# A change to a kernel

A Trainium2 kernel in raw Bass. Each change is traced through the code before it is run; then its result is given, and at the end why.

## The inputs

From the reference program:

~~~python
D_MODEL = 1024
BATCH = 1
SEQ = 512
DEPTH = 1
DA_HEADS = 8
DA_HEAD_DIM = 64
DA_V_DIM = 2 * DA_HEAD_DIM
DA_QK_WIDTH = DA_HEADS * 2 * DA_HEAD_DIM
DA_V_WIDTH = DA_HEADS * DA_V_DIM
DA_Q_BLOCK = 128
SSD_D_INNER = 2 * D_MODEL
SSD_HEAD_DIM = 64
SSD_HEADS = SSD_D_INNER // SSD_HEAD_DIM
SSD_GROUPS = 4
SSD_HEADS_PER_GROUP = SSD_HEADS // SSD_GROUPS
SSD_D_STATE = 128
SSD_BC_WIDTH = SSD_GROUPS * SSD_D_STATE
SSD_XBC_WIDTH = SSD_D_INNER + 2 * SSD_BC_WIDTH
SSD_CONV = 4
SSD_CHUNK = 256
DT_MIN = 0.001
DT_MAX = 0.1
N_BRANCHES = 2
IN_SPLITS = (DA_QK_WIDTH, DA_QK_WIDTH, DA_V_WIDTH, SSD_D_INNER, SSD_XBC_WIDTH, SSD_HEADS, N_BRANCHES * D_MODEL)
IN_WIDTH = sum(IN_SPLITS)
PEER_N_KEYS = 128
PEER_N_EXPERTS = PEER_N_KEYS * PEER_N_KEYS
PEER_HEADS = 8
PEER_TOPK = 16
PEER_QUERY_DIM = 256
PEER_HALF_DIM = PEER_QUERY_DIM // 2
PEER_TOKEN_BLOCK = 512
ALPHA = (2 * DEPTH) ** 0.25
BETA = (8 * DEPTH) ** -0.25
EPS = 1e-5
DEPTH_2 = 2
CHUNK = 64
N_MIXERS = 2
NEG = -1e30
def setup_inputs(seed=0):
    out = dict(first_inputs(seed))
    for name, value in second_inputs(seed + 1).items():
        if name != "x":
            out[name + "_2"] = value
    return out
def setup_inputs(seed=0):
    import zlib
    import numpy as np
    out = dict(_drawn_inputs(seed))
    spreads = {}
    factors = {'b_ada': 5.397,
     'conv_b': 8.0,
     'd_skip': 8.0,
     'ssd_norm_w': 6.539,
     'lambda_q1': 5.484,
     'lambda_k1': 8.0,
     'lambda_q2': 8.0,
     'lambda_k2': 8.0,
     'da_subln_w': 7.525,
     'rw_w2_2': 8.0,
     'rw_a0_2': 8.0,
     'rw_k_k_2': 8.0,
     'rw_k_a_2': 8.0,
     'rw_gn_w_2': 8.0,
     'rw_gn_b_2': 23.952,
     'ml_conv_b_2': 8.0,
     'ml_b_i_2': 64.0,
     'ml_hn_w_2': 8.0}
    for name, (base, spread) in spreads.items():
        noise = np.random.default_rng([zlib.crc32(name.encode()), seed]).standard_normal(out[name].shape)
        drawn = base * np.exp(spread * noise) if base else spread * noise
        out[name] = jnp.asarray(drawn.astype(out[name].dtype))
    for name, factor in factors.items():
        out[name] = (out[name] * factor).astype(out[name].dtype)
    return out
~~~

## The kernel

This version passes the check below. Parts that the changes do not touch are left out, as marked.

~~~python
from contextlib import ExitStack
import numpy as np
import concourse.bass as bass
from concourse import mybir
ALU = mybir.AluOpType
ACT = mybir.ActivationFunctionType
AX_X = mybir.AxisListType.X
F32 = mybir.dt.float32
F32R = mybir.dt.float32r
I32 = mybir.dt.int32
U32 = mybir.dt.uint32
P = 128
S = 512
# ... lines 14 to 57 left out
    def sb(self, name, shape, dt=F32):
        return self.ctx.enter_context(self.nc.sbuf_tensor(f"{self.name}_{name}", shape, dt))
# ... lines 60 to 86 left out
        last = nc.tensor.matmul(out, w[:, k], x[:, k], start=(k == 0), stop=(k == n - 1))
# ... lines 88 to 92 left out
        last = nc.tensor.matmul(out, w[1][:, k], x[0][:, k], start=False, stop=(k == n - 1))
# ... lines 94 to 101 left out
        act_s, silu_done, stepped, summed, biased, piece_scaled, piece_added, masked = (ph.sem(n) for n in (
            "act", "silu_done", "stepped", "summed", "biased", "piece_scaled", "piece_added", "masked"))
# ... lines 104 to 234 left out
HALF = ADA_CHUNK // 2
# ... lines 236 to 248 left out
        last = nc.tensor.matmul(out[:, n:n + 1], part[:, n * P:(n + 1) * P], C.ones[:, 0:1], start=True, stop=True)
# ... lines 250 to 260 left out
    at = 48 * layer
# ... lines 262 to 277 left out
        at = slice(tb * P, (tb + 1) * P)
# ... lines 279 to 290 left out
        self.order = order
        self.index = {(name, j): n for n, (name, j, _) in enumerate(order)}
        self.who = {(name, j): w for name, j, w in order}
        self.place, counts = {}, {}
# ... lines 295 to 312 left out
    first = sum(counts[:i])
    return list(range(first, first + counts[i]))
def branch_rounds():
    order = [("dt", 0, "v")]
    def add(n, *steps):
        order.extend((name, n, who) for name, who in steps)
    for i in range(BR_SLOTS + 1):
        p, cur = i - 1, i < BR_SLOTS
# ... lines 321 to 373 left out
    R = Rounds(branch_rounds())
# ... lines 375 to 391 left out
        chain_s = ph.sem("chain")
# ... lines 393 to 410 left out
        mx, nb, sums, rec = (ph.sb(n, [P, 8]) for n in ("mx", "nb", "sums", "rec"))
# ... lines 412 to 415 left out
        bank = ph.ps("bank", [P, BANKS, S])
        gacc = ph.ps("gacc", [P, S])
        flat = C.H[:].rearrange("p a n -> p (a n)")
        ea, at = flat[:, 0:20 * P], flat[:, 20 * P:30 * P]
        t0, t1, dt, cum, one = (yo[0:32, 0], yo[0:32, 1], yo[0:32, 2], yo[0:32, 3], sqb[0:32])
        def of(name, n):
            return bank[:, R.index[name, n] % BANKS]
# ... lines 423 to 498 left out
                def result(name, n):
                    pe.wait_ge(kept_s if R.who[name, n] == "s" else kept_v, R.place[name, n])
# ... lines 501 to 670 left out
                def keep(name, n, dst, func=ACT.Copy, part=slice(None), **kw):
                    act.wait_ge(rounds, R.index[name, n] + 1)
                    nc.scalar.activation(dst, of(name, n)[:, part], func, **kw).then_inc(kept_s, 1)
# ... lines 674 to 829 left out
                def read(name, n):
                    dve.wait_ge(rounds, R.index[name, n] + 1)
                    return of(name, n)
                def kept(ins, name, n):
                    ins.then_inc(kept_v, 1)
                    dve.wait_ge(kept_v, R.place[name, n])
# ... lines 836 to 891 left out
                def output_inverse(p):
                    dve.wait_ge(kept_s, R.place["os", p])
                    nc.vector.reciprocal(small[:, 1], small[:, 0]).then_inc(o_inv, 1)
# ... lines 895 to 975 left out
    for sb in range(TB):
        last = nc.vector.tensor_scalar(e[:, cb_slice(sb)], rows[:, sb * P:S], col(sb), 0.0, ALU.subtract, ALU.min)
# ... lines 978 to 982 left out
def mix_phase(nc, io, C, late):
    W = MIX_TILES
    T = len(W)
    BANKS, SLOTS, STAGE, RING, PARTS, LAG = 5, 2, 4, 3, 4, 3
# ... lines 987 to 1012 left out
        bank = ph.ps("bank", [P, BANKS, S])
# ... lines 1014 to 1018 left out
        def of(kind, i):
            return bank[:, number(kind, i) % BANKS]
# ... lines 1021 to 1219 left out
        x_high, x_low, w_high, w_low, projected, kept, squared, added, summed = (ph.sem(n) for n in (
            "x_high", "x_low", "w_high", "w_low", "projected", "kept", "squared", "added", "summed"))
# ... lines 1222 to 1224 left out
        sq, total = ph.sb("sq", [P, 2, S]), ph.sb("total", [P, S])
# ... lines 1226 to 1307 left out
HEADS_PEER, TOPK = 8, 16
# ... lines 1309 to 1320 left out
SCORE_TILES = 144
GATE_BLOCK = 32
GROUP = 4
# ... lines 1324 to 1330 left out
FIRST_DOTS, HEAD_DOTS, LAST_DOTS = 8, 12, 4
# ... lines 1332 to 1338 left out
    first = FIRST_DOTS + HEAD_DOTS * (i - 2)
# ... lines 1340 to 1375 left out
def peer_phase(nc, io, C):
    SLOTS, BANKS, LOADS = 4, 2, 3
# ... lines 1378 to 1383 left out
    GATE_CUT = BLOCKS // GATE_PARTS
# ... lines 1385 to 1402 left out
        chain_s, tabled = ph.sem("chain"), ph.sem("tabled")
# ... lines 1404 to 1418 left out
        index = ph.sb("index", [P, TB, 2, TOPK], U32)
# ... lines 1420 to 1422 left out
        place = ph.sb("place", [P, 3, TB, TOPK], U32)
# ... lines 1424 to 1428 left out
        first, second = ph.sb("first", [P, 2 * GROUP, P]), ph.sb("second", [P, 2 * GROUP, P])
# ... lines 1430 to 1440 left out
        sq = words[:, 0:4 * S].rearrange("p (r n) -> p r n", n=S)
# ... lines 1442 to 2030 left out
CHUNK = 64
CHUNKS = S // CHUNK
# ... lines 2033 to 2036 left out
DOWN_PARTS = [(0, 8), (8, 8), (16, 6)]
FF_UNITS = UP_TILES + len(DOWN_PARTS) * KT
def swiglu_phase(nc, io, C, layer):
    with Phase(nc, f"ff{layer}") as ph:
        BANKS, SLOTS = 4, 2
# ... lines 2042 to 2058 left out
        row, sq, total, tmp = prod[:, 0], act_sb, prod[:, 0], C.H
# ... lines 2060 to 2279 left out
def rwkv_project_phase(nc, io, C, rkv, wl, al, gl, gl2):
    TILES, SLOTS, BANKS, STAGE, RING = 24, 2, 4, 4, 12
# ... lines 2282 to 2286 left out
    with Phase(nc, "rwproj") as ph:
# ... lines 2288 to 2290 left out
        (small_loaded, diff_s, small_mixed, small_done, mixed, x_high, x_low, freed, w_high, w_low, projected, kept) = (
            ph.sem(n) for n in ("small_loaded", "diff", "small_mixed", "small_done", "mixed", "x_high", "x_low", "freed",
                                "w_high", "w_low", "projected", "kept"))
# ... lines 2294 to 2310 left out
        with ph.block() as block:
# ... lines 2312 to 2436 left out
            def _(act):
# ... lines 2438 to 2468 left out
                for t in range(TILES):
# ... lines 2470 to 2476 left out
                    nc.scalar.activation(rkv[:, t], acc[:, t % BANKS], ACT.Copy).then_inc(kept, 1)
                    if m == 1 and n < 2:
                        for k in range(RING - KT):
                            high(KT * (n + 1) + k)
# ... lines 2481 to 2521 stand in the diff
    for name, j, _ in order:
        size = 2 if name in RW_PAIRED else 1
# ... lines 2524 to 2526 left out
        first[name, j] = at
# ... lines 2528 to 2532 left out
def rwkv_heads_phase(nc, io, C, rkv, wl, al, gl, gl2):
    R = Rounds(rwkv_order())
    FIRST, OWNERS = rwkv_banks(R.order)
    HALVES = (slice(0, 64), slice(64, 128))
# ... lines 2537 to 2546 stand in the diff
        T = {n: ph.sb(n, [P, 2, S]) for n in ("sgw", "a", "sq", "cum", "ce", "dc", "kk", "k2", "ka", "bt", "bon", "AT",
                                              "akt", "x", "y", "q", "bhm", "khm", "vtm", "ht")}
        SAME = {"kt": "sgw", "arb": "a", "rt": "cum", "at": "ce", "kh": "dc", "ark": "kk", "atm": "k2", "bh": "ka",
                "ft": "AT", "m1": "akt", "st": "akt", "p": "x", "qm": "q"}
        T.update({n: T[m] for n, m in SAME.items()})
        gate = ph.sb("gate", [P, 3, S])
        lev = ph.sb("lev", [P, 2, S])
        wc = ph.sb("wc", [P, 2, CHUNKS])
        norm, inv = ph.sb("norm", [P, 2, 2, 8]), ph.sb("inv", [P, 2, 2, 8])
        eps = ph.sb("eps", [P, 1])
        strict64, ident64 = ph.sb("strict64", [P, CHUNK]), ph.sb("ident64", [P, CHUNK])
# ... lines 2558 to 2564 stand in the diff
        def buf(name, j):
            return T[name][:, j % 2]
        def chunked(x):
            return x.rearrange("p (c t) -> p c t", t=CHUNK)
        def halves(x):
            return x.rearrange("p (r n) -> p r n", r=2)
        def blocks(x):
            return x.rearrange("p (r m t) -> p r m t", r=2, t=CHUNK)
        def by_parity(x):
            return x.rearrange("p (m b t) -> p b m t", b=2, t=CHUNK)
        def rows_of(name, h, c):
            return c % 2 if name in BY_TIME or name in BY_TIME_TURNED else h
        def columns_of(name, h, c):
# ... lines 2578 to 2583 left out
            else:
                at = c * CHUNK
# ... lines 2586 to 2593 stand in the diff
            return rkv[:, 8 + j]
        def v_of(j):
            return rkv[:, 16 + j]
        def of(name, j):
            at = FIRST[name, j]
            return bank[:, at:at + 2, 0:HALF] if name in RW_PAIRED else bank[:, at]
        def like(name, x):
            return halves(x) if name in RW_PAIRED else x
        def blocks_of(x):
            return x.rearrange("p r (m t) -> p r m t", t=CHUNK)
        def wide(m):
            return m.unsqueeze(1).broadcast_to([P, CHUNKS, CHUNK])
        def wide_blocks(m):
            return m.unsqueeze(1).unsqueeze(1).broadcast_to([P, 2, CHUNKS // 2, CHUNK])
        with ph.block() as block:
# ... lines 2609 to 2615 left out
            def _(pe):
                issued = iter(R.order)
                def result(name, j):
                    pe.wait_ge(kept_s if R.who[name, j] == "s" else kept_v, R.place[name, j])
                def begin(name, j):
# ... lines 2621 to 2624 left out
                def paired(first, rows, out_half, c):
                    at = (c // 2) * CHUNK
                    return bank[HALVES[out_half], first + rows, at:at + CHUNK]
                def product_of(name, j, left, right):
# ... lines 2629 to 2641 left out
                def turn_heads(name, j, src):
# ... lines 2643 to 2648 left out
                def lora(name, j):
# ... lines 2650 to 2657 left out
                def head_sums(name, j, src):
# ... lines 2659 to 2663 left out
                def block_sums(name, j, src):
                    nc.tensor.matmul(bank[:, begin(name, j)], C.ones_bd[:], src, start=True, stop=True).then_inc(rounds, 1)
                def inputs_of_state(j, c):
                    for h in range(2):
                        out = gy[HALVES[h], c % 2, 0:CHUNK]
                        nc.tensor.matmul(out, piece("bhm", j, h, c), piece("qm", j, h, c), start=True, stop=False)
                        last = nc.tensor.matmul(out, piece("khm", j, h, c), piece("vtm", j, h, c), start=False,
                                                stop=(c == 0))
                    last.then_inc(g_ready if c == 0 else given, 1)
                def chain(j, c):
# ... lines 2674 to 2680 stand in the diff
                    if c == 1:
                        result("ft", j)
                    pe.wait_ge(states, 7 * j + c)
                    pe.wait_ge(given, 6 * j + c)
                    for h in range(2):
                        last = nc.tensor.matmul(gy[HALVES[h], c % 2, 0:CHUNK], piece("ft", j, h, c),
                                                piece("st", j, h, c), start=False, stop=True)
                    last.then_inc(chained, 1)
# ... lines 2689 to 2720 stand in the diff
                    result(f"x{n}", i)
                    out = bank[:, begin(f"y{n}", i)]
# ... lines 2723 to 2726 left out
                def grow(i, n):
                    result(f"q{n}", i)
# ... lines 2729 to 2835 stand in the diff
                    act.wait_ge(rounds, R.index[name, j] + 1)
                    src = of(name, j) if part is None else of(name, j)[:, part]
                    nc.scalar.activation(like(name, dst), src, func, **kw).then_inc(kept_s, 1)
                def square_keys(j):
                    nc.scalar.activation(buf("sq", j), k_of(j), ACT.Square, scale=C.v("k_k", j)).then_inc(squared, 1)
                def decay_rate(j):
                    keep("lw", j, buf("sgw", j), ACT.Sigmoid, bias=C.v("w0", j))
                def in_rate(j):
                    keep("la", j, buf("a", j), ACT.Sigmoid, bias=C.v("a0", j))
                def gates(j):
                    if j >= 3:
                        act.wait_ge(pair_done, j - 2)
                    keep("lg", j, gate[:, j % 3])
                def key_norms(j):
                    keep("nk", j, norm[:, 0, j % 2], ACT.Sqrt, part=slice(0, 8))
                def decay_exps(j):
                    act.wait_ge(decays, j + 1)
                    for dst, src in ((wc[:, j % 2], chunked(buf("cum", j))[:, :, CHUNK - 1]), (buf("ce", j), buf("ce", j)),
                                     (buf("dc", j), buf("dc", j))):
                        nc.scalar.activation(dst, src, ACT.Exp, scale=DECAY).then_inc(exps, 1)
                def total_exps(j):
                    cum = buf("cum", j)
# ... lines 2858 to 2866 stand in the diff
                def output_spread(j):
                    keep("va", j, norm[:, 1, j % 2], ACT.Sqrt, part=slice(0, 8), scale=1.0 / CHUNK, bias=eps[:])
                def expand(made, j, which, dst, done):
                    act.wait_ge(made, j + 1)
                    nc.scalar.activation(dst.rearrange("p (n d) -> p n d", d=CHUNK),
                                         inv[:, which, j % 2].unsqueeze(2).broadcast_to([P, 8, CHUNK]), ACT.Copy
# ... lines 2873 to 2932 stand in the diff
                    pool.wait_ge(kept_v, R.place["at", i])
# ... lines 2934 to 2940 stand in the diff
                link = Chain(dve, chain_s)
                tt = nc.vector.tensor_tensor
                stt = nc.vector.scalar_tensor_tensor
                def read(name, j):
                    dve.wait_ge(rounds, R.index[name, j] + 1)
                    return of(name, j)
                def kept(ins, name, j):
                    ins.then_inc(kept_v, 1)
                    dve.wait_ge(kept_v, R.place[name, j])
                def masked(name, j, dst, mask):
                    kept(tt(blocks(buf(dst, j)), blocks_of(read(name, j)), wide_blocks(mask), ALU.mult), name, j)
                def first_inverse(j):
# ... lines 2953 to 2955 left out
                def grown(name, j):
                    x = by_parity(buf("x", j))
                    kept(tt(x, x, blocks_of(read(name, j)), ALU.add), name, j)
                def decays_of(j):
                    dve.wait_ge(kept_s, R.place["lw", j])
                    link(nc.vector.tensor_tensor_scan(buf("cum", j), C.carry[:], buf("sgw", j), 0.0, ALU.mult, ALU.add))
                    link(tt(buf("ce", j), buf("cum", j), buf("sgw", j), ALU.subtract))
                    cum = chunked(buf("cum", j))
                    tt(chunked(buf("dc", j)), cum[:, :, CHUNK - 1:CHUNK].broadcast_to([P, CHUNKS, CHUNK]), cum,
                       ALU.subtract).then_inc(decays, 1)
                def key_inverse(j):
# ... lines 2967 to 2969 left out
                def weighted_keys(j):
                    dve.wait_ge(kept_s, R.place["la", j])
                    link(nc.vector.tensor_scalar(buf("k2", j), buf("a", j), -1.0, C.v("k_a", j), ALU.add, ALU.mult))
                    link(stt(out=buf("k2", j), in0=buf("k2", j), scalar=1.0, in1=k_of(j), op0=ALU.add, op1=ALU.mult))
# ... lines 2974 to 2979 stand in the diff
                    stt(out=buf("at", j), in0=buf("kk", j), scalar=-1.0, in1=buf("ce", j), op0=ALU.mult, op1=ALU.mult)
                    tt(buf("bt", j), buf("ka", j), buf("sgw", j), ALU.mult).then_inc(at_bt, 1)
                def bonus_factors(j):
                    stt(out=buf("sq", j), in0=r_of(j), scalar=C.v("r_k", j), in1=buf("k2", j), op0=ALU.mult,
                        op1=ALU.mult).then_inc(rk_made, 1)
                def reading_factors(j):
                    dve.wait_ge(exps, 5 * j + 5)
                    tt(buf("rt", j), r_of(j), buf("cum", j), ALU.mult).then_inc(rt_made, 1)
                def key_factors(j):
                    tt(buf("kt", j), buf("k2", j), buf("sgw", j), ALU.mult).then_inc(kt_made, 1)
                def end_factors(j):
                    tt(buf("bh", j), buf("ka", j), buf("dc", j), ALU.mult)
                    tt(buf("kh", j), buf("k2", j), buf("dc", j), ALU.mult).then_inc(bh_kh, 1)
                def first_state(j):
                    dve.wait_ge(g_ready, j + 1)
                    nc.vector.tensor_copy(buf("st", j)[:, CHUNK:2 * CHUNK], gy[:, 0, 0:CHUNK]).then_inc(states, 1)
                def next_state(j, c):
                    dve.wait_ge(chained, 6 * j + c)
                    dve.wait_ge(states, 7 * j + c)
# ... lines 2999 to 3004 stand in the diff
                def output_inverse(j):
                    dve.wait_ge(kept_s, R.place["va", j])
                    nc.vector.reciprocal(inv[:, 1, j % 2], norm[:, 1, j % 2]).then_inc(inv_v, 1)
                def output(j):
# ... lines 3009 to 3017 left out
                link(nc.vector.memset(lower64[:], 0.0))
# ... lines 3019 to 3087 stand in the diff
    tiles = []
    for i in range(ML_PAIRS):
        tiles += [("q", i), ("k", i), ("v", 2 * i), ("v", 2 * i + 1), ("g", 2 * i), ("g", 2 * i + 1)]
    return tiles + [("y", t) for t in range(KT)]
def mlstm_rounds():
    order = [("nf", 0, "v"), ("gi", 0, "s"), ("gf", 0, "s")]
    def add(n, *steps):
        order.extend((name, n, who) for name, who in steps)
    for i in range(ML_PAIRS + 1):
        p, cur = i - 1, i < ML_PAIRS
# ... lines 3098 to 3134 left out
def mlstm_phase(nc, io, C):
    R = Rounds(mlstm_rounds())
    W = mlstm_tiles()
    BANKS, SLOTS = 8, 2
    PAIRS, LAST = ML_PAIRS, ML_PAIRS - 1
# ... lines 3140 to 3150 left out
        chain_s = ph.sem("chain")
# ... lines 3152 to 3161 left out
        num, sq, frow = (ph.sb(n, [P, 2, S]) for n in ("num", "sq", "frow"))
# ... lines 3163 to 3169 left out
        bank = ph.ps("bank", [P, BANKS, S])
# ... lines 3171 to 3173 left out
        def of(name, n):
            return bank[:, R.index[name, n] % BANKS]
# ... lines 3176 to 3178 left out
        def buf(h):
            return h % 4
# ... lines 3181 to 3211 left out
                def result(name, n):
                    pe.wait_ge(kept_s if R.who[name, n] == "s" else kept_v, R.place[name, n])
# ... lines 3214 to 3361 left out
                def keep(name, n, dst, func=ACT.Copy):
                    act.wait_ge(rounds, R.index[name, n] + 1)
                    nc.scalar.activation(dst, of(name, n), func).then_inc(kept_s, 1)
# ... lines 3365 to 3658 left out
        def sb(name, shape):
            return ctx.enter_context(nc.sbuf_tensor(name, shape, F32))
# ... lines 3661 to 3671 left out
        def sb(name, shape, dt=F32):
            return ctx.enter_context(nc.sbuf_tensor(name, shape, dt))
# ... lines 3674 to 3678 left out
        self.keep, self.keep64, self.strict = sb("keep", [P, P]), sb("keep64", [P, 64]), sb("strict", [P, P])
        self.level = sb("level", [P, 6, P])
# ... lines 3681 to 3697 left out
        C = Consts(nc, ctx)
# ... lines 3699 to 3781 left out
~~~

## The check

Each version is built for the chip and then run in the instruction-level simulator with its race detector on. The run must end, and the outputs must be finite and agree with the reference within bounds. A version can fail by a data race, a semaphore race, a deadlock, NaN or inf, wrong values, a read of memory that it has not written, or a refusal by the build. The simulator fills memory that was never written with NaN and refuses most reads of bytes that still belong to an earlier tile. The race detector takes semaphore waits and drains, with what follows from them, as order. Queue order serves between TensorE's matmuls and transposes, except in the row-tile case below; on another engine it does not order a compute instruction's write after an earlier compute instruction's read, whatever the distance. It also counts as data races, when nothing orders them, two engines on one PSUM bank and 32-partition quadrant, reads included; two matmuls from different row tiles of one tiling mode into one bank and quadrant; and two Pool instructions in which different Q7 cores both read or both write the same 16 partitions, the cores being counted from each operand's start partition. A wait on an engine's compute instruction covers its earlier compute instructions. Most reads of SBUF or PSUM bytes last written under another tensor's name are refused, padding included.

## Change 1, to the kernel above

~~~diff
--- before.py
+++ after.py
@@ -2481,41 +2481,45 @@
 RW_PAIRS = KT
 RW_BANKS = 6
 RW_PAIRED = {"at", "x0", "akt", "x1", "x2", "x3", "x4", "x5", "q1", "q2", "q3", "q4", "q5", "m1", "arb", "ark", "p", "qm",
-             "ht", "ft"}
+             "ht", "ft", "yw"}
+def rwkv_rounds():
+    for i in range(-1, RW_PAIRS + 2):
+        yield i, *(0 <= j < RW_PAIRS for j in (i + 1, i, i - 1, i - 2))
 def rwkv_order():
     order = []
     def add(j, *steps):
-        order.extend((name, j, who) for name, who in steps)
-    add(0, ("lw", "s"), ("la", "s"), ("lg", "s"), ("nk", "s"), ("nb", "v"))
-    for i in range(RW_PAIRS):
-        prv, nxt = i > 0, i + 1 < RW_PAIRS
-        add(i, ("at", "v"), ("x0", "v"), ("akt", "v"), ("bhm", "s"), ("khm", "s"), ("bo", "v"), ("q1", "s"), ("y0", "s"),
-            ("vtm", "s"), ("atm", "s"), ("x1", "v"), ("m1", "s"), ("q2", "s"), ("y1", "s"))
-        if nxt:
-            add(i + 1, ("lw", "s"))
-        add(i, ("x2", "v"))
-        add(i, ("q3", "s"), ("y2", "s"))
-        if nxt:
-            add(i + 1, ("lg", "s"))
+        if 0 <= j < RW_PAIRS:
+            order.extend((name, j, who) for name, who in steps)
+    for i, *_ in rwkv_rounds():
+        n, p, o = i + 1, i - 1, i - 2
+        add(i, ("at", "v"))
+        add(p, ("x4", "v"))
+        add(n, ("nk", "s"))
+        add(i, ("x0", "v"))
+        add(n, ("lw", "s"))
+        add(p, ("q5", "s"))
+        add(o, ("vb", "v"))
+        add(p, ("y4", "s"))
+        add(n, ("lg", "s"))
+        add(p, ("x5", "v"))
+        add(i, ("y0", "s"))
+        add(p, ("y5", "s"))
+        add(i, ("q1", "s"), ("akt", "v"))
+        add(p, ("p", "s"), ("qm", "s"))
+        add(i, ("x1", "v"))
+        add(p, ("ft", "s"), ("ht", "v"), ("yw", "s"))
+        add(i, ("q2", "s"), ("y1", "s"))
+        add(n, ("la", "s"))
+        add(i, ("bhm", "s"), ("arb", "v"), ("x2", "v"))
+        add(n, ("nb", "v"))
+        add(i, ("ark", "v"), ("atm", "s"), ("y2", "s"), ("q3", "s"))
+        add(p, ("yb", "v"))
+        add(i, ("m1", "s"))
+        add(n, ("vtm", "s"))
         add(i, ("x3", "v"))
-        if nxt:
-            add(i + 1, ("la", "s"))
-        add(i, ("q4", "s"), ("y3", "s"), ("x4", "v"))
-        if prv:
-            add(i - 1, ("mu", "v"))
-        add(i, ("arb", "v"), ("q5", "s"), ("y4", "s"))
-        if nxt:
-            add(i + 1, ("nk", "s"))
-        if prv:
-            add(i - 1, ("va", "s"))
-        add(i, ("x5", "v"), ("ark", "v"), ("y5", "s"))
-        if nxt:
-            add(i + 1, ("nb", "v"))
-        add(i, ("p", "s"), ("qm", "s"))
-        if prv:
-            add(i - 1, ("vb", "v"))
-        add(i, ("ht", "v"), ("ft", "s"))
-    add(RW_PAIRS - 1, ("mu", "v"), ("va", "s"), ("vb", "v"))
+        add(p, ("mu", "v"))
+        add(i, ("q4", "s"), ("khm", "s"), ("y3", "s"), ("bo", "v"))
+        add(p, ("va", "s"))
     return order
 def rwkv_banks(order):
     first, owners, last, at = {}, {}, {}, 0
@@ -2537,10 +2541,10 @@
     HALF = S // 2
     with Phase(nc, "rw") as ph:
         names = ("out_loaded", "masks", "rounds", "kept_s", "kept_v", "squared", "exps", "decays", "inv_k", "at_bt",
-                 "kt_made", "bh_kh", "rt_made", "rk_made", "levels", "g_ready", "given", "y_within", "states", "chained", "y_ready",
-                 "y_kept", "squares", "inv_v", "rows_k", "rows_v", "pair_done")
+                 "kt_made", "bh_kh", "rt_made", "rk_made", "levels", "g_ready", "given", "states", "chained",
+                 "squares", "inv_v", "rows_k", "rows_v", "pair_done")
         (out_loaded, masks, rounds, kept_s, kept_v, squared, exps, decays, inv_k, at_bt, kt_made, bh_kh, rt_made,
-         rk_made, levels, g_ready, given, y_within, states, chained, y_ready, y_kept, squares, inv_v, rows_k, rows_v, pair_done) = (
+         rk_made, levels, g_ready, given, states, chained, squares, inv_v, rows_k, rows_v, pair_done) = (
             ph.sem(n) for n in names)
         chain_s = ph.sem("chain")
         w2, a2, g2, g2b = lora_weights(C)
@@ -2558,7 +2562,6 @@
         level64, lower64 = ph.sb("level64", [P, 6, CHUNK]), ph.sb("lower64", [P, CHUNK])
         bank = ph.ps("bank", [P, RW_BANKS, S])
         gy = ph.ps("gy", [P, 2, S])
-        ybank = gy[:, :, HALF:S]
         BY_TIME = {"AT", "akt", "arb", "ark", "p", "qm"}
         BY_TIME_TURNED = {"x", "bhm", "khm", "vtm"}
         BY_HEAD_PARITY = {"q", "m1", "ht", "ft"}
@@ -2586,8 +2589,8 @@
             return slice(at, at + CHUNK)
         def piece(name, j, h, c):
             return T[name][HALVES[rows_of(name, h, c)], j % 2, columns_of(name, h, c)]
-        def level_piece(n, h, c):
-            return lev[HALVES[c % 2], n % 2, columns_of("AT", h, c)]
+        def level_piece(i, n, h, c):
+            return lev[HALVES[c % 2], (5 * i + n) % 2, columns_of("AT", h, c)]
         def r_of(j):
             return rkv[:, j]
         def k_of(j):
@@ -2674,7 +2677,7 @@
                     if c == 0:
                         result("qm", j)
                         if j:
-                            pe.wait_ge(y_kept, j)
+                            pe.wait_ge(states, 7 * j)
                         inputs_of_state(j, 0)
                         inputs_of_state(j, 1)
                         return
@@ -2689,32 +2692,32 @@
                     if c < CHUNKS - 2:
                         inputs_of_state(j, c + 1)
                 def outputs_within(j):
+                    result("qm", j)
                     result("ark", j)
-                    pe.wait_ge(states, 7 * j + 7)
+                    first = begin("yw", j)
                     for c in range(CHUNKS):
-                        at = (c // 2) * CHUNK
                         for h in range(2):
-                            out = ybank[HALVES[h], c % 2, at:at + CHUNK]
-                            nc.tensor.matmul(out, piece("qm", j, h, c), piece("arb", j, h, c), start=(c < 2), stop=False)
+                            out = paired(first, c % 2, h, c)
+                            nc.tensor.matmul(out, piece("qm", j, h, c), piece("arb", j, h, c), start=True, stop=False)
                             last = nc.tensor.matmul(out, piece("vtm", j, h, c), piece("ark", j, h, c), start=False,
-                                                    stop=False)
-                    last.then_inc(y_within, 1)
+                                                    stop=True)
+                    last.then_inc(rounds, 1)
                 def outputs_before(j):
                     result("ht", j)
-                    pe.wait_ge(y_within, j + 1)
+                    pe.wait_ge(states, 7 * j + 7)
+                    out = bank[:, begin("yb", j)]
                     for c in range(1, CHUNKS):
-                        at = (c // 2) * CHUNK
                         for h in range(2):
-                            last = nc.tensor.matmul(ybank[HALVES[h], c % 2, at:at + CHUNK], piece("st", j, h, c),
-                                                    piece("ht", j, h, c), start=False, stop=(c >= CHUNKS - 2))
-                    last.then_inc(y_ready, 1)
+                            last = nc.tensor.matmul(out[HALVES[h], c * CHUNK:(c + 1) * CHUNK], piece("st", j, h, c),
+                                                    piece("ht", j, h, c), start=True, stop=True)
+                    last.then_inc(rounds, 1)
                 def level(i, n):
                     result(f"x{n - 1}", i)
                     pe.wait_ge(levels, 5 * i + n)
                     first = begin(f"q{n}", i)
                     for c in range(CHUNKS):
                         for h in range(2):
-                            last = nc.tensor.matmul(paired(first, c % 2, h, c), level_piece(n, h, c), piece("x", i, h, c),
+                            last = nc.tensor.matmul(paired(first, c % 2, h, c), level_piece(i, n, h, c), piece("x", i, h, c),
                                                     start=True, stop=True)
                     last.then_inc(rounds, 1)
                 def turned(i, n):
@@ -2729,107 +2732,110 @@
                     result(f"y{n - 1}", i)
                     product_of(f"x{n}", i, "y", "q")
                 pe.wait_ge(masks, 1)
-                for name in ("lw", "la", "lg"):
-                    lora(name, 0)
-                pe.wait_ge(squared, 1)
-                head_sums("nk", 0, buf("sq", 0))
-                pe.wait_ge(rows_k, 1)
-                turn("nb", 0, buf("ka", 0))
-                for i in range(RW_PAIRS):
-                    prv, nxt = i > 0, i + 1 < RW_PAIRS
-                    pe.wait_ge(at_bt, i + 1)
-                    product_of("at", i, "bt", "at")
-                    product_of("x0", i, "at", "bt")
+                for i, nxt, cur, prv, old in rwkv_rounds():
+                    if cur:
+                        pe.wait_ge(at_bt, i + 1)
+                        product_of("at", i, "bt", "at")
                     if prv:
-                        chain(i - 1, 1)
-                    pe.wait_ge(kt_made, i + 1)
-                    product_of("akt", i, "kt", "at")
-                    pe.wait_ge(bh_kh, i + 1)
-                    turn("bhm", i, buf("bh", i))
-                    turn("khm", i, buf("kh", i))
-                    if prv:
-                        chain(i - 1, 2)
-                    pe.wait_ge(rk_made, i + 1)
-                    block_sums("bo", i, buf("sq", i))
-                    level(i, 1)
-                    turned(i, 0)
-                    if prv:
-                        chain(i - 1, 3)
-                    turn("vtm", i, v_of(i))
-                    turn_heads("atm", i, buf("at", i))
-                    grow(i, 1)
-                    if prv:
-                        chain(i - 1, 4)
-                    result("akt", i)
-                    result("vtm", i)
-                    product_of("m1", i, "akt", "vtm")
-                    level(i, 2)
-                    turned(i, 1)
-                    if prv:
-                        chain(i - 1, 5)
-                    if nxt:
-                        lora("lw", i + 1)
-                    grow(i, 2)
-                    if prv:
-                        chain(i - 1, 6)
-                    level(i, 3)
-                    turned(i, 2)
-                    if nxt:
-                        lora("lg", i + 1)
-                    grow(i, 3)
-                    if prv:
-                        outputs_within(i - 1)
-                    if nxt:
-                        lora("la", i + 1)
-                    level(i, 4)
-                    turned(i, 3)
-                    if prv:
-                        outputs_before(i - 1)
-                    grow(i, 4)
-                    if prv:
-                        pe.wait_ge(y_kept, i)
-                        block_sums("mu", i - 1, buf("y", i - 1))
-                    pe.wait_ge(rt_made, i + 1)
-                    product_of("arb", i, "bt", "rt")
-                    level(i, 5)
-                    turned(i, 4)
+                        grow(i - 1, 4)
                     if nxt:
                         pe.wait_ge(squared, i + 2)
                         head_sums("nk", i + 1, buf("sq", i + 1))
+                    if cur:
+                        product_of("x0", i, "at", "bt")
+                    if nxt:
+                        lora("lw", i + 1)
+                    if prv:
+                        level(i - 1, 5)
+                    if old:
+                        pe.wait_ge(rows_v, i - 1)
+                        turn("vb", i - 2, buf("bhm", i - 2))
+                    if prv:
+                        turned(i - 1, 4)
+                    if nxt:
+                        lora("lg", i + 1)
+                    if prv:
+                        grow(i - 1, 5)
+                    if cur:
+                        turned(i, 0)
+                    if prv:
+                        turned(i - 1, 5)
+                    if cur:
+                        level(i, 1)
+                        pe.wait_ge(kt_made, i + 1)
+                        product_of("akt", i, "kt", "at")
+                    if prv:
+                        result("y5", i - 1)
+                        result("atm", i - 1)
+                        product_of("p", i - 1, "y", "atm")
+                        result("m1", i - 1)
+                        product_of("qm", i - 1, "y", "m1")
+                    if cur:
+                        grow(i, 1)
+                    if prv:
+                        result("p", i - 1)
+                        result("bhm", i - 1)
+                        product_of("ft", i - 1, "p", "bhm")
+                        chain(i - 1, 0)
+                        result("arb", i - 1)
+                        product_of("ht", i - 1, "p", "arb")
+                        outputs_within(i - 1)
+                        chain(i - 1, 1)
+                    if cur:
+                        level(i, 2)
+                        turned(i, 1)
+                    if nxt:
+                        lora("la", i + 1)
+                    if cur:
+                        pe.wait_ge(bh_kh, i + 1)
+                        turn("bhm", i, buf("bh", i))
+                    if prv:
+                        chain(i - 1, 2)
+                    if cur:
+                        pe.wait_ge(rt_made, i + 1)
+                        product_of("arb", i, "bt", "rt")
+                    if prv:
+                        chain(i - 1, 3)
+                    if cur:
+                        grow(i, 2)
+                    if prv:
+                        chain(i - 1, 4)
+                    if nxt:
+                        pe.wait_ge(rows_k, i + 2)
+                        turn("nb", i + 1, buf("ka", i + 1))
+                    if cur:
+                        product_of("ark", i, "kt", "rt")
+                    if prv:
+                        chain(i - 1, 5)
+                    if cur:
+                        turn_heads("atm", i, buf("at", i))
+                    if prv:
+                        chain(i - 1, 6)
+                    if cur:
+                        turned(i, 2)
+                        level(i, 3)
+                    if prv:
+                        outputs_before(i - 1)
+                    if cur:
+                        result("akt", i)
+                        result("vtm", i)
+                        product_of("m1", i, "akt", "vtm")
+                    if nxt:
+                        turn("vtm", i + 1, v_of(i + 1))
+                    if cur:
+                        grow(i, 3)
+                    if prv:
+                        result("yb", i - 1)
+                        block_sums("mu", i - 1, buf("y", i - 1))
+                    if cur:
+                        level(i, 4)
+                        turn("khm", i, buf("kh", i))
+                        turned(i, 3)
+                        pe.wait_ge(rk_made, i + 1)
+                        block_sums("bo", i, buf("sq", i))
                     if prv:
                         pe.wait_ge(squares, i)
                         head_sums("va", i - 1, buf("x", i - 1))
-                    grow(i, 5)
-                    product_of("ark", i, "kt", "rt")
-                    turned(i, 5)
-                    if nxt:
-                        pe.wait_ge(rows_k, i + 2)
-                        turn("nb", i + 1, buf("ka", i + 1))
-                    result("y5", i)
-                    result("atm", i)
-                    product_of("p", i, "y", "atm")
-                    result("m1", i)
-                    product_of("qm", i, "y", "m1")
-                    if prv:
-                        pe.wait_ge(rows_v, i)
-                        turn("vb", i - 1, buf("bhm", i - 1))
-                    result("p", i)
-                    result("arb", i)
-                    product_of("ht", i, "p", "arb")
-                    result("bhm", i)
-                    product_of("ft", i, "p", "bhm")
-                    chain(i, 0)
-                last_pair = RW_PAIRS - 1
-                for c in range(1, CHUNKS - 1):
-                    chain(last_pair, c)
-                outputs_within(last_pair)
-                outputs_before(last_pair)
-                pe.wait_ge(y_kept, RW_PAIRS)
-                block_sums("mu", last_pair, buf("y", last_pair))
-                pe.wait_ge(squares, RW_PAIRS)
-                head_sums("va", last_pair, buf("x", last_pair))
-                pe.wait_ge(rows_v, RW_PAIRS)
-                turn("vb", last_pair, buf("bhm", last_pair))
             @block.scalar
             def _(act):
                 def keep(name, j, dst, func=ACT.Copy, part=None, **kw):
@@ -2858,9 +2864,13 @@
                     nc.scalar.activation(buf("sgw", j), cum, ACT.Exp, scale=-DECAY).then_inc(exps, 1)
                     act.wait_ge(exps, 5 * j + 4)
                     nc.scalar.activation(cum, cum, ACT.Exp, scale=DECAY).then_inc(exps, 1)
-                def keep_output(j):
-                    act.wait_ge(y_ready, j + 1)
-                    nc.scalar.activation(by_parity(buf("y", j)), blocks_of(ybank), ACT.Copy).then_inc(y_kept, 1)
+                def first_turned(j):
+                    if j >= 2:
+                        act.wait_ge(pair_done, j - 1)
+                    keep("y0", j, buf("y", j))
+                def keep_within(j):
+                    act.wait_ge(rounds, R.index["yw", j] + 1)
+                    nc.scalar.activation(by_parity(buf("y", j)), blocks_of(of("yw", j)), ACT.Copy).then_inc(kept_s, 1)
                 def square_outputs(j):
                     act.wait_ge(kept_v, R.place["mu", j])
                     nc.scalar.activation(buf("x", j), buf("y", j), ACT.Square).then_inc(squares, 1)
@@ -2873,60 +2883,59 @@
                                          ).then_inc(done, 1)
                 act.wait_ge(masks, 1)
                 square_keys(0)
-                decay_rate(0)
-                in_rate(0)
-                gates(0)
-                key_norms(0)
-                expand(inv_k, 0, 0, buf("ka", 0), rows_k)
-                decay_exps(0)
-                total_exps(0)
-                for i in range(RW_PAIRS):
-                    prv, nxt = i > 0, i + 1 < RW_PAIRS
-                    keep("bhm", i, buf("bhm", i))
-                    keep("khm", i, buf("khm", i))
-                    keep("q1", i, buf("q", i))
-                    keep("y0", i, buf("y", i))
-                    keep("vtm", i, buf("vtm", i))
-                    keep("atm", i, buf("atm", i))
-                    keep("m1", i, buf("m1", i))
-                    keep("q2", i, buf("q", i))
-                    keep("y1", i, buf("y", i))
+                for i, nxt, cur, prv, old in rwkv_rounds():
+                    if old:
+                        output_spread(i - 2)
+                        expand(inv_v, i - 2, 1, buf("bhm", i - 2), rows_v)
                     if nxt:
-                        square_keys(i + 1)
+                        key_norms(i + 1)
                         decay_rate(i + 1)
-                    keep("q3", i, buf("q", i))
-                    keep("y2", i, buf("y", i))
+                    if prv:
+                        keep("q5", i - 1, buf("q", i - 1))
+                        keep("y4", i - 1, buf("y", i - 1))
                     if nxt:
                         gates(i + 1)
+                    if cur:
+                        first_turned(i)
+                    if prv:
+                        keep("y5", i - 1, buf("y", i - 1))
+                    if cur:
+                        keep("q1", i, buf("q", i))
+                    if prv:
+                        keep("p", i - 1, buf("p", i - 1))
+                        keep("qm", i - 1, buf("qm", i - 1))
+                        keep("ft", i - 1, buf("ft", i - 1))
+                        keep_within(i - 1)
+                    if cur:
+                        keep("q2", i, buf("q", i))
+                        keep("y1", i, buf("y", i))
+                    if nxt:
+                        expand(inv_k, i + 1, 0, buf("ka", i + 1), rows_k)
                         in_rate(i + 1)
-                    keep("q4", i, buf("q", i))
-                    keep("y3", i, buf("y", i))
-                    if prv:
-                        keep_output(i - 1)
+                    if cur:
+                        keep("bhm", i, buf("bhm", i))
                     if nxt:
                         decay_exps(i + 1)
-                    keep("q5", i, buf("q", i))
-                    keep("y4", i, buf("y", i))
+                        total_exps(i + 1)
+                    if cur:
+                        act.wait_ge(rk_made, i + 1)
+                        keep("atm", i, buf("atm", i))
+                        keep("y2", i, buf("y", i))
+                        keep("q3", i, buf("q", i))
+                        keep("m1", i, buf("m1", i))
                     if nxt:
-                        total_exps(i + 1)
+                        keep("vtm", i + 1, buf("vtm", i + 1))
+                    if cur:
+                        keep("q4", i, buf("q", i))
                     if prv:
                         square_outputs(i - 1)
-                    if nxt:
-                        key_norms(i + 1)
-                    if prv:
-                        output_spread(i - 1)
-                    keep("y5", i, buf("y", i))
-                    if nxt:
-                        expand(inv_k, i + 1, 0, buf("ka", i + 1), rows_k)
-                    if prv:
-                        expand(inv_v, i - 1, 1, buf("bhm", i - 1), rows_v)
-                    keep("p", i, buf("p", i))
-                    keep("qm", i, buf("qm", i))
-                    keep("ft", i, buf("ft", i))
-                keep_output(RW_PAIRS - 1)
-                square_outputs(RW_PAIRS - 1)
-                output_spread(RW_PAIRS - 1)
-                expand(inv_v, RW_PAIRS - 1, 1, buf("bhm", RW_PAIRS - 1), rows_v)
+                    if cur:
+                        keep("khm", i, buf("khm", i))
+                        keep("y3", i, buf("y", i))
+                    if 0 <= i + 2 < RW_PAIRS:
+                        if cur:
+                            act.wait_ge(rounds, R.index["bo", i] + 1)
+                        square_keys(i + 2)
             @block.gpsimd
             def _(pool):
                 for i in range(RW_PAIRS):
@@ -2934,7 +2943,9 @@
                     for n in range(1, 6):
                         if n > 2:
                             pool.wait_ge(rounds, R.index[f"q{n - 2}", i] + 1)
-                        nc.gpsimd.tensor_tensor(chunked(lev[:, n % 2]), chunked(buf("AT", i)), wide(level64[:, n]),
+                        elif i:
+                            pool.wait_ge(rounds, R.index[f"q{n + 3}", i - 1] + 1)
+                        nc.gpsimd.tensor_tensor(chunked(lev[:, (5 * i + n) % 2]), chunked(buf("AT", i)), wide(level64[:, n]),
                                                 ALU.mult).then_inc(levels, 1)
             @block.vector
             def _(dve):
@@ -2974,6 +2985,7 @@
                 def unit_keys(j):
                     kept(stt(out=buf("kk", j), in0=k_of(j), scalar=C.v("k_k", j), in1=read("nb", j), op0=ALU.mult,
                              op1=ALU.mult), "nb", j)
+                def rated_keys(j):
                     link(tt(buf("ka", j), buf("kk", j), buf("a", j), ALU.mult))
                 def first_factors(j):
                     dve.wait_ge(exps, 5 * j + 5)
@@ -2999,6 +3011,10 @@
                     at = slice(c * CHUNK, (c + 1) * CHUNK)
                     stt(out=buf("st", j)[:, (c + 1) * CHUNK:(c + 2) * CHUNK], in0=buf("st", j)[:, at],
                         scalar=wc[:, j % 2, c:c + 1], in1=gy[:, c % 2, 0:CHUNK], op0=ALU.mult, op1=ALU.add).then_inc(states, 1)
+                def output_sum(j):
+                    dve.wait_ge(kept_s, R.place["yw", j])
+                    y = buf("y", j)[:, CHUNK:S]
+                    kept(tt(y, y, read("yb", j)[:, CHUNK:S], ALU.add), "yb", j)
                 def center(j):
                     kept(stt(out=buf("y", j), in0=read("mu", j), scalar=-1.0 / CHUNK, in1=buf("y", j), op0=ALU.mult,
                              op1=ALU.add), "mu", j)
@@ -3019,69 +3035,69 @@
                 link(nc.vector.tensor_copy(lower64[:, 0:CHUNK:2], ident64[:, 1:CHUNK:2]))
                 nc.vector.memset(eps[:], EPS_GN).then_inc(masks, 1)
                 dve.wait_ge(masks, 1)
-                decays_of(0)
-                weighted_keys(0)
-                key_inverse(0)
-                unit_keys(0)
-                first_factors(0)
-                key_factors(0)
-                bonus_factors(0)
-                end_factors(0)
-                for i in range(RW_PAIRS):
-                    prv, nxt = i > 0, i + 1 < RW_PAIRS
+                for i, nxt, cur, prv, old in rwkv_rounds():
+                    if cur:
+                        first_factors(i)
+                        end_factors(i)
+                    if prv:
+                        kept(tt(buf("bon", i - 1), v_of(i - 1), read("bo", i - 1), ALU.mult), "bo", i - 1)
+                    if cur:
+                        masked("at", i, "AT", strict64[:])
+                    if prv:
+                        grown("x4", i - 1)
+                    if old:
+                        output_inverse(i - 2)
+                    if cur:
+                        first_inverse(i)
+                    if old:
+                        output(i - 2)
+                    if prv:
+                        grown("x5", i - 1)
+                    if cur:
+                        key_factors(i)
+                        bonus_factors(i)
+                        masked("akt", i, "akt", strict64[:])
+                        grown("x1", i)
                     if prv:
                         first_state(i - 1)
-                    masked("at", i, "AT", strict64[:])
-                    first_inverse(i)
+                    if cur:
+                        reading_factors(i)
+                    if prv:
+                        kept(tt(blocks(buf("ht", i - 1)), blocks_of(read("ht", i - 1)), by_parity(buf("rt", i - 1)), ALU.add),
+                             "ht", i - 1)
+                    if nxt:
+                        key_inverse(i + 1)
                     if prv:
                         next_state(i - 1, 1)
-                    masked("akt", i, "akt", strict64[:])
+                    if nxt:
+                        decays_of(i + 1)
                     if prv:
                         next_state(i - 1, 2)
-                    kept(tt(buf("bon", i), v_of(i), read("bo", i), ALU.mult), "bo", i)
-                    if prv:
                         next_state(i - 1, 3)
-                    grown("x1", i)
+                    if cur:
+                        masked("arb", i, "arb", C.keep64[:])
                     if prv:
                         next_state(i - 1, 4)
-                    reading_factors(i)
+                    if cur:
+                        grown("x2", i)
+                    if nxt:
+                        unit_keys(i + 1)
                     if prv:
                         next_state(i - 1, 5)
-                    grown("x2", i)
+                    if cur:
+                        masked("ark", i, "ark", C.keep64[:])
                     if prv:
                         next_state(i - 1, 6)
                     if nxt:
-                        decays_of(i + 1)
-                    grown("x3", i)
-                    grown("x4", i)
+                        weighted_keys(i + 1)
+                    if prv:
+                        output_sum(i - 1)
+                    if nxt:
+                        rated_keys(i + 1)
+                    if cur:
+                        grown("x3", i)
                     if prv:
                         center(i - 1)
-                    if nxt:
-                        weighted_keys(i + 1)
-                    masked("arb", i, "arb", C.keep64[:])
-                    if nxt:
-                        key_inverse(i + 1)
-                    if prv:
-                        output_inverse(i - 1)
-                    grown("x5", i)
-                    masked("ark", i, "ark", C.keep64[:])
-                    if nxt:
-                        bonus_factors(i + 1)
-                        unit_keys(i + 1)
-                        first_factors(i + 1)
-                    if prv:
-                        output(i - 1)
-                    if nxt:
-                        key_factors(i + 1)
-                        end_factors(i + 1)
-                    kept(tt(blocks(buf("ht", i)), blocks_of(read("ht", i)), by_parity(buf("rt", i)), ALU.add), "ht", i)
-                last_pair = RW_PAIRS - 1
-                first_state(last_pair)
-                for c in range(1, CHUNKS - 1):
-                    next_state(last_pair, c)
-                center(last_pair)
-                output_inverse(last_pair)
-                output(last_pair)
 ML_PAIRS = 4
 ML_TILES = 6 * ML_PAIRS
 def mlstm_tiles():
~~~

### Trace

1. The hunks, in order.
   - `RW_PAIRED` gains `"yw"`. `rwkv_rounds()` yields i from -1 to 9 with flags for pairs i+1, i, i-1, i-2, and `rwkv_order` is rebuilt on it.
   - Semaphores `y_within`, `y_ready`, `y_kept` go, and so does `ybank`.
   - `level_piece` and the Pool writes index `lev` by `(5 * i + n) % 2`.
   - `chain(j, 0)` waits `states >= 7 * j` in place of `y_kept`.
   - `outputs_within` writes round `yw` (two banks), and `outputs_before` writes round `yb` (one bank).
   - The PE, Scalar and Vector loops are reordered across three or four live pairs.
   - Scalar gains `first_turned` and `keep_within`, and loses `keep_output`. Vector gains `rated_keys` and `output_sum`.
   - Pool gains a wait on `q4`/`q5` of pair i-1.

2. Does the PE issue order equal the new list? For round i the list is at(i), x4(p), nk(n), x0(i), lw(n), q5(p), vb(o), y4(p), lg(n), x5(p), y0(i), y5(p), q1, akt, p(p), qm(p), x1, ft(p), ht(p), yw(p), q2, y1, la(n), bhm, arb, x2, nb(n), ark, atm, y2, q3, yb(p), m1, vtm(n), x3, mu(p), q4, khm, y3, bo, va(p). The PE body issues exactly these.
   - Scalar "s" entries: va is kept at the head of the next round by `output_spread(i - 2)`, then nk, lw, q5, y4, lg, y0, y5, q1, p, qm, ft, yw, q2, y1, la, bhm, atm, y2, q3, m1, vtm, q4, khm, y3. This agrees.
   - Vector "v" entries: bo is kept at the head of the next round, then at, x4, x0, vb, x5, akt, x1, ht, arb, x2, nb, ark, yb, x3, mu. This agrees, down to i=8 (bo of pair 7) and i=9 (vb of pair 7).

3. PSUM of the new rounds. For `yw`, `qm`, `arb`, `vtm` and `ark` all give row half c%2, and `paired(first, c % 2, h, c)` puts them in bank first + c%2, so each bank sees one row tile. Each start/stop pair closes before the next start in that bank and quadrant. For `yb`, `st` and `ht` have row half h and write partitions of half h, so there is one row tile per quadrant. `yw` column (c//2)*64 in bank c%2, read through `by_parity`, lands at c*64, which is where `yb` puts chunk c. `output_sum` has one PSUM input and one SBUF input, which is legal. The bank reuse wait inside `begin` is left out; only its call is visible.

4. `gy` without `y_kept`: could pair j overwrite `gy` before pair j-1 has been read? `first_state` plus six `next_state` calls give 7 increments per pair. Pair 1 therefore waits `states >= 7`, which includes `next_state(0, 6)`. That closes it for both banks.

5. `lev`: i=1, n=1 has slot 6%2=0, last used by number 4 (pair 0, n=4), and Pool waits for q4(0). n=2 has slot 1, last used by number 5, and Pool waits for q5(0). n=3 has slot 0, used by number 6, and it waits for q1(1). Each slot is covered.

6. The pair distance is now two rounds with two-slot buffers, so pair n=i+1 shares slots with p=i-1 in the same round. Each shared buffer in round i=1 (n=2, p=0, slot 0):
   - `vtm`: PE turns vtm(2) after `chain(0, 5)` has issued the last `inputs_of_state(0, 6)`, and Scalar's keep waits for that round. Ordered.
   - `sgw`/`kt`: akt(0) and ark(0) were read in round 0, before lw(2).
   - `a`/`arb`: ht(0) and yw(0) precede la(2) on PE.
   - `cum`/`rt`: the ht(0) add reads `rt` and its `kept` wait comes before `decays_of(2)`. arb and ark of pair 0 are earlier PE work.
   - `ce`/`at` and `dc`/`kh`: atm(0) and khm(0) were issued in round 0.
   - `k2`/`atm` and `kk`/`ark`: `p` and `yw` of pair 0 precede la(2) and nb(2).
   - `y`: y0 of pair 2 waits `pair_done >= 1`. Where `pair_done` is raised is left out.
   - `sq`: `square_keys(2)` at the end of round 0 waits for bo(0).

7. One buffer remains: `wc = ph.sb("wc", [P, 2, CHUNKS])`, unchanged. Its writer is `decay_exps(j)`: `act.wait_ge(decays, j + 1)`, then Exp into `wc[:, j % 2]`. Its reader is `next_state(j, c)`: `scalar=wc[:, j % 2, c:c + 1]`. Can the write of pair 2 meet the reads of pair 0, both in slot 0?

8. Vector order in round 1: `key_inverse(2)`, `next_state(0, 1)`, `decays_of(2)`, `next_state(0, 2)`, `next_state(0, 3)`, then arb(1), `next_state(0, 4)`, x2(1), unit_keys(2), `next_state(0, 5)`, ark(1), `next_state(0, 6)`. In the old loop `decays_of(i + 1)` stood after `next_state(i - 1, 6)`, so `decays` covered all six reads. Now `decays` reaches 3 after only the first read.

9. Scalar in round 1 before `decay_exps(2)`: keep q2(1), y1(1), `expand(inv_k, 2, ...)`, `in_rate(2)`, keep bhm(1), and the wait `decays >= 3`. Could bhm's round imply the later reads? PE issues `turn("bhm", 1)` before `chain(0, 2)`, and `next_state(0, 2)` waits `chained >= 2`, which comes after that. So nothing Scalar waited for includes `next_state(0, 2)` to `(0, 6)`. In the other direction, `next_state(0, c)` waits only `chained` and `states`. PE up to `chain(0, 2)` has waited for bhm(1)'s inputs and nothing of `exps`. Scalar's Exp into `wc[:, 0]` and Vector's reads of `wc[:, 0, 2:7]` therefore have no edge between them.

10. Do later waits hide it? `chain(0, 3)` follows arb(1), and `chain(0, 4)` follows x2(1). Through reused banks these might wait for some Scalar keeps, but `next_state(0, 2)` depends only on `chained` from before arb(1). The Trainium skill's overview says engines are independent processors and that unsynced access to the same memory is a real hazard. In value terms, an early Exp would scale pair 0's state by pair 2's decays, finite but wrong.

11. A deadlock before round 1? In round -1, nk, lw, lg, la, nb and vtm of pair 0 each depend on earlier items only. In round 0 the Scalar wait `rk_made >= 1` is met by `bonus_factors(0)`, which comes before akt. In round 2 `first_turned(2)` waits for `output(0)`, which needs x0(2) and vb(0), both issued before y0(2). No cycle shows.

12. Forecast: round orders, PSUM groups, `gy` and `lev` hold. The fault is `wc`, with two slots and three live pairs. Moving `decays_of(i + 1)` ahead of `next_state(i - 1, 2)` frees Scalar to overwrite decays still being read. The missing edge is there on every schedule from round 1, so the race detector should report it before any comparison of values.

Verdict before the run: it fails with a data race (chance of passing: 4 in 100).

### Result

The version failed with a data race.

~~~text
RaceCondition: Single-core race (core 0)
READ(rw_wc) without proper synchronization with prior op WRITE(rw_wc) which is Activation instruction #1353, but this READ is only synchronized with Activation instructions through #1347.
Prior Instruction I-26008 : ACT Activation wait:S[rw_decays]>=3 out=[dt.float32@rw_wc_set:[[16, 128], [1, 8]]] in=[dt.float32@rw_cum_set+63:[[1024, 128], [64, 8]], 0, -0.6065306597126334, 0] func=ActivationFunctionType.Exp  update:S[rw_exps]++1
Current Instruction I-26678 : DVE TensorScalarPtr wait:S[rw_states]>=2 out=[dt.float32@rw_akt_set+192:[[1024, 128], [1, 64]]] in=[dt.float32@rw_akt_set+128:[[1024, 128], [1, 64]], dt.float32@rw_wc_set+2:[[16, 128], [1, 1]], dt.float32@rw_gy_set:[[1024, 128], [1, 64]]] op0=AluOpType.mult reverse0=False op1=AluOpType.add reverse1=False apply_transpose=False is_tensor_scalar_addr=False is_scalar_tensor_tensor=True is_tensor_tensor_scan=False negate_second_output=False  update:S[rw_states]++1
~~~

## Why change 1 failed

Another version passed the same check. Against the failing version:

~~~diff
--- before.py
+++ after.py
@@ -2555,7 +2555,7 @@
         T.update({n: T[m] for n, m in SAME.items()})
         gate = ph.sb("gate", [P, 3, S])
         lev = ph.sb("lev", [P, 2, S])
-        wc = ph.sb("wc", [P, 2, CHUNKS])
+        wc = ph.sb("wc", [P, 3, CHUNKS])
         norm, inv = ph.sb("norm", [P, 2, 2, 8]), ph.sb("inv", [P, 2, 2, 8])
         eps = ph.sb("eps", [P, 1])
         strict64, ident64 = ph.sb("strict64", [P, CHUNK]), ph.sb("ident64", [P, CHUNK])
@@ -2856,7 +2856,7 @@
                     keep("nk", j, norm[:, 0, j % 2], ACT.Sqrt, part=slice(0, 8))
                 def decay_exps(j):
                     act.wait_ge(decays, j + 1)
-                    for dst, src in ((wc[:, j % 2], chunked(buf("cum", j))[:, :, CHUNK - 1]), (buf("ce", j), buf("ce", j)),
+                    for dst, src in ((wc[:, j % 3], chunked(buf("cum", j))[:, :, CHUNK - 1]), (buf("ce", j), buf("ce", j)),
                                      (buf("dc", j), buf("dc", j))):
                         nc.scalar.activation(dst, src, ACT.Exp, scale=DECAY).then_inc(exps, 1)
                 def total_exps(j):
@@ -3010,7 +3010,7 @@
                     dve.wait_ge(states, 7 * j + c)
                     at = slice(c * CHUNK, (c + 1) * CHUNK)
                     stt(out=buf("st", j)[:, (c + 1) * CHUNK:(c + 2) * CHUNK], in0=buf("st", j)[:, at],
-                        scalar=wc[:, j % 2, c:c + 1], in1=gy[:, c % 2, 0:CHUNK], op0=ALU.mult, op1=ALU.add).then_inc(states, 1)
+                        scalar=wc[:, j % 3, c:c + 1], in1=gy[:, c % 2, 0:CHUNK], op0=ALU.mult, op1=ALU.add).then_inc(states, 1)
                 def output_sum(j):
                     dve.wait_ge(kept_s, R.place["yw", j])
                     y = buf("y", j)[:, CHUNK:S]
~~~

The message names both ends. The write is the Exp of `decay_exps(2)`: it waits `decays` at 3 and writes `rw_wc_set`, slot 0, because `wc[:, j % 2]` gives 0 for pair 2. The read is `next_state(0, 2)`: it waits `states` at 2 and takes its scalar at `rw_wc_set+2`, slot 0, chunk 2.

In round 1 Vector now runs `next_state(0, 1)`, then `decays_of(2)`, and only then `next_state(0, 2)` to `next_state(0, 6)`. So `decays` reaching 3 covers one of the six reads and releases Scalar before the other five. Those five wait for `chained` and `states`, which say nothing about pair 2's Exp. In the old loop `decays_of(i + 1)` stood after `next_state(i - 1, 6)`, so the same two slots were safe.

The repair makes `wc` three slots and indexes both write and read by `j % 3`. Pair 2 then writes slot 2. Slot 0 is next written for pair 3, after `decays_of(3)` in round 2, which follows all six reads of pair 0. This is a cure.

The rule is the message's: two engines touched the same bytes with no synchronization. A chip would be exposed too: the Trainium skill's overview calls unsynced concurrent access a real hazard. Pair 0's state could be scaled by pair 2's decays (not run).

The trace in hindsight. The forecast was right. Steps 7 to 9 decided it, down to the pair, slot and reads 2 to 6.

Step 9 is false in "nothing of `exps`". bhm(1) needs `bh_kh`, and `end_factors(1)` follows `first_factors(1)`, which waits `exps` at 10. Pair 2's `wc` write is increment 11, so the gap stands.

Step 10 is false in "depends only on `chained`": the code and message also show `states` at 2.

Step 6 is false in "Each shared buffer": `ka`/`bh`, `norm` and `inv` are not tested there. Step 7 is false in "One buffer remains" for the same reason.

Step 6 leaves `pair_done` open, yet step 11 ties it to `output(0)`, whose lines are left out. The doubt in step 10 about reused banks is settled for read 2 by the message. The repaired version's pass shows no deadlock in the simulator.

To carry over. When a software pipeline is reordered, check every rotating buffer: the signal that releases the next write into a slot must follow the last read of that slot, here the `decays` increment against all six `wc` reads.
